# A change to a kernel

A Trainium2 kernel in Tile for eight cores. Each change is traced through the code before it is run; then its result is given, and at the end why.

## The inputs

From the reference program:

~~~python
D_MODEL = 2048
BATCH = 1
SEQ = 256
DEPTH = 1
CHUNK = 64
MIX_WIDTH = D_MODEL
CONV_CH = MIX_WIDTH // 2
SSM_CH = MIX_WIDTH - CONV_CH
CONV_WIDTH = 31
SSM_GROUP_WIDTH = 16
SSM_GROUPS = SSM_CH // SSM_GROUP_WIDTH
SSM_STATE = 64
IN_COLS = 2 * CONV_CH + 2 * SSM_CH
N_GROUPS = 4
EXPERTS_PER_GROUP = 8
TOP_K = 2
D_EXPERT = 512
EPS = 1e-6
kernel_name = 'hymba_conformer_s5_hmoe_trunk'
~~~

The reference program's inputs, by name, type and shape, before any split over the cores:

~~~text
x: bfloat16 [1, 256, 2048]
c: bfloat16 [1, 2048]
w_ada: bfloat16 [1, 2048, 12288]
b_ada: bfloat16 [1, 12288]
norm1_g: bfloat16 [1, 2048]
w_in: bfloat16 [1, 2048, 4096]
conv_w: bfloat16 [1, 31, 1024]
conv_b: bfloat16 [1, 1024]
conv_ln_g: bfloat16 [1, 1024]
conv_ln_b: bfloat16 [1, 1024]
ssm_a_re: bfloat16 [1, 64, 64]
ssm_a_im: bfloat16 [1, 64, 64]
ssm_b_re: bfloat16 [1, 64, 64, 16]
ssm_b_im: bfloat16 [1, 64, 64, 16]
ssm_c_re: bfloat16 [1, 64, 16, 64]
ssm_c_im: bfloat16 [1, 64, 16, 64]
ssm_d: bfloat16 [1, 1024]
ssm_log_dt: bfloat16 [1, 64]
out_norm_conv_g: bfloat16 [1, 1024]
out_norm_ssm_g: bfloat16 [1, 1024]
w_out: bfloat16 [1, 2048, 2048]
norm2_g: bfloat16 [1, 2048]
router_group_w: bfloat16 [1, 2048, 4]
router_group_b: bfloat16 [1, 4]
router_expert_w: bfloat16 [1, 4, 2048, 8]
router_expert_b: bfloat16 [1, 4, 8]
exp_w_gate: bfloat16 [1, 4, 8, 2048, 512]
exp_w_up: bfloat16 [1, 4, 8, 2048, 512]
exp_w_down: bfloat16 [1, 4, 8, 512, 2048]
final_norm_g: bfloat16 [2048]
~~~

## The kernel

This version passes the check below. Parts that the changes do not touch are left out, as marked.

~~~python
import numpy as np
import ml_dtypes
import concourse.bass as bass
import concourse.tile as tile
from concourse import mybir
BF = mybir.dt.bfloat16
F32 = mybir.dt.float32
ALU = mybir.AluOpType
AF = mybir.ActivationFunctionType
AX = mybir.AxisListType
RG = [list(range(8))]
ALL8 = ("core_a", "core_b", "hbm")
EPS = 1e-6
MAGIC = 12582912.0
HOOK = None
def input_shard_spec():
    return {
        "conv_w": (None, None, ALL8),
        "conv_b": (None, ALL8),
        "conv_ln_g": (None, ALL8),
        "conv_ln_b": (None, ALL8),
        "ssm_a_re": (None, ALL8, None),
# ... lines 23 to 35 left out
def _const_table():
    q = np.arange(128)
    ident = np.eye(128)
# ... lines 39 to 42 left out
    iota = np.tile(np.arange(256)[None, :], (128, 1))
# ... lines 44 to 47 left out
    return np.concatenate(
        [ident, upper, ones, same_i, gmask, e2, e8, iota], axis=1
    ).astype(ml_dtypes.bfloat16)
def kernel(tc, ins, outs):
    nc = tc.nc
    V, S, T, G, SP = nc.vector, nc.scalar, nc.tensor, nc.gpsimd, nc.sync
    pid = nc.partition_id()
    out = outs[0]
    def dump(name, ap):
        if HOOK is not None:
            HOOK(nc, name, ap)
    stream = []
    def wload(o, i, depth=3):
        d = SP.dma_start(out=o, in_=i)
        if len(stream) >= depth:
            tc.add_manual_dep(
                d.ins,
                stream[-depth].ins.name,
                mybir.DependencyInfo(mybir.DependencyClass.Sync, mybir.DependencyReason.DATA),
                reason="stream window",
            )
        stream.append(d)
        return d
    with (
        tc.tile_pool(name="big", bufs=1) as big,
        tc.tile_pool(name="mo", bufs=1) as mo,
        tc.tile_pool(name="mid", bufs=1) as mid,
        tc.tile_pool(name="ps", bufs=1, space=bass.MemoryType.PSUM) as pp,
    ):
        K1 = 1024
        where = {}
        def put(pool, base, items):
            off = base
            for nm, kb in items:
                where[nm] = (pool, int(off))
                off += int(kb * 1024)
            return off
        put(big, 96.25 * K1, [("tab", 8), ("magT", 4), ("pa", 4), ("pb", 4), ("pc", 4), ("pd", 4), ("st1", 2), ("BT", 1), ("bb", 0.75)])
        put(big, 80 * K1, [("g2row", 1)])
        put(big, 64 * K1, [("rre", 4), ("rim", 4)])
        for a, b in (("rnd", "pa"), ("junk", "pb"), ("diag", "pc"), ("q1", "pa"), ("q2", "pb"), ("q3", "pc"), ("q4", "pd"), ("bm", "pd")):
            where[a] = where[b]
        put(mo, 0, [("wo", 8), ("Y", 16), ("XG", 8), ("LG", 2.5), ("dg", 8)])
        where["ypart"] = where["wo"]
        where["xg"] = where["dg"]
        put(mo, 8 * K1, [("sgm0", 2), ("sgm1", 2), ("hm0", 1), ("hm1", 1), ("hmT", 2), ("yE0", 2), ("yE1", 2), ("Sel", 1), ("SelW", 1), ("SWT", 1)])
        end = put(mo, 42.5 * K1, [("zp", 1.25), ("zz", 2), ("u", 1), ("gt", 1), ("sgt", 1), ("valB", 1), ("th", 1), ("yv", 1), ("gt2", 1), ("ys4", 1), ("yc2", 1), ("yhs", 1), ("yhc", 1), ("vr", 2)])
        end = max(end, put(mo, 42.5 * K1, [("t1", 2), ("t2", 2), ("x1T", 2), ("x1gT", 2), ("sqx", 2), ("x1gb", 1), ("x1gt", 1), ("x1t", 2), ("rB0", 1), ("rB1", 1), ("xoT", 1)]))
        end = max(end, put(mo, 42.5 * K1, [("ysl", 8), ("O", 8)]))
        end = put(mo, end, [("x1F", 2)])
        where["stq1"] = where["th"]
        where["stq0"] = where["valB"]
        where["x2"] = where["sgm0"]
        where["sq2"] = where["sgm1"]
        where["of"] = where["hm0"]
        def at(shape, dt, name):
            pool, off = where[name]
            return pool.tile(shape, dt, name=name, offset=off)
        def bank(i, shape, dt=F32, name=None):
            return pp.tile(shape, dt, tag=f"bank{i}", name=name or f"bank{i}")
        ct = mid.tile([46, 128], BF, name="ct")
        SP.dma_start(out=ct[0:16, :], in_=ins["c"][0].rearrange("(k p) -> k p", p=128))
        cst_d = nc.inline_tensor(_const_table(), name="cst_table")
        cst = mid.tile([128, 7 * 128 + 256], BF, name="cst")
        SP.dma_start(out=cst[:], in_=cst_d[:, :])
        ident, upper, ones, same_i, gmask, e2, e8 = [cst[:, 128 * i : 128 * (i + 1)] for i in range(7)]
        iota = cst[:, 896:1152]
        b6 = ins["b_ada"][0].rearrange("(m d) -> m d", m=6)
        ada6 = ins["w_ada"][0].rearrange("(k p) (m d) -> p k m d", p=128, m=6)
        def load_ada(m, kb):
            t = big.tile([128, 16, 256], BF, name=f"wada{m}", offset=int(kb * K1))
            for hh in range(2):
                wload(t[:, 8 * hh : 8 * hh + 8, :], ada6[:, 8 * hh : 8 * hh + 8, m, bass.ds(pid * 256, 256)])
            return t
        wada = [load_ada(0, 16)]
        for m in range(6):
            SP.dma_start(
                out=ct[16 + 2 * m : 18 + 2 * m, :],
                in_=b6[m, bass.ds(pid * 256, 256)].rearrange("(b c) -> b c", b=2),
            )
        SP.dma_start(out=ct[28:44, :], in_=ins["norm1_g"][0].rearrange("(k p) -> k p", p=128))
        SP.dma_start(out=ct[44:46, :], in_=ins["norm2_g"][0, bass.ds(pid * 256, 256)].rearrange("(b c) -> b c", b=2))
        wada += [load_ada(1, 24)]
        rt = mid.tile([45, 128], BF, name="rt")
        SP.dma_start(out=rt[0:31, :], in_=ins["conv_w"][0])
        for i, nm in enumerate(["conv_b", "conv_ln_g", "conv_ln_b", "out_norm_conv_g", "out_norm_ssm_g", "ssm_d"]):
            SP.dma_start(out=rt[31 + i : 32 + i, :], in_=ins[nm][:, :])
        SP.dma_start(out=rt[37:41, :], in_=ins["ssm_a_re"][0].rearrange("(b g) p -> b (g p)", b=4))
        SP.dma_start(out=rt[41:45, :], in_=ins["ssm_a_im"][0].rearrange("(b g) p -> b (g p)", b=4))
        ldr = mid.tile([1, 8], BF, name="ldr")
        SP.dma_start(out=ldr[:], in_=ins["ssm_log_dt"][:, :])
        xt = big.tile([128, 2, 2048], BF, name="xt", offset=64 * K1)
        xs = ins["x"][0].rearrange("(b p) d -> p b d", p=128)
        wload(xt[:, 0, :], xs[:, 0, :])
        bts = mid.tile([128, 2, 4, 16], BF, name="bts")
        cts = mid.tile([128, 2, 2, 64], BF, name="cts")
        for i, nm in enumerate(["ssm_b_re", "ssm_b_im"]):
            SP.dma_start(out=bts[:, i], in_=ins[nm][0].rearrange("(b g) p h -> (g p) b h", b=4))
        for i, nm in enumerate(["ssm_c_re", "ssm_c_im"]):
            SP.dma_start(out=cts[:, i, 0, :], in_=ins[nm][0].rearrange("g h p -> (g h) p"))
        wload(xt[:, 1, :], xs[:, 1, :])
        win = big.tile([128, 16, 4, 128], BF, name="win", offset=0)
        wi = ins["w_in"][0].rearrange("(k p) (f d) -> p k f d", p=128, f=4)
        for f in (2, 0, 1, 3):
            wload(win[:, :, f, :], wi[:, :, f, bass.ds(pid * 128, 128)])
        wada += [load_ada(m, 32 + 8 * (m - 2)) for m in range(2, 6)]
        wo = at([128, 16, 256], BF, "wo")
        wov = ins["w_out"][0].rearrange("(k p) c -> p k c", p=128)
        for hh in (1, 0):
            wload(wo[:, 8 * hh : 8 * hh + 8, :], wov[:, 8 * hh : 8 * hh + 8, bass.ds(pid * 256, 256)])
        fr = mid.tile([72, 2, 256], BF, name="fr")
        SP.dma_start(out=fr[64:72, 0, :], in_=ins["final_norm_g"][:].rearrange("(r c) -> r c", r=8))
        SP.dma_start(out=fr[64:72, 1, :], in_=b6[5].rearrange("(r c) -> r c", r=8))
        RWb = mid.tile([128, 2, 36], BF, name="RWb")
        SP.dma_start(out=RWb[:, :, 0:4], in_=ins["router_group_w"][0, bass.ds(pid * 256, 256), :].rearrange("(b p) g -> p b g", p=128))
        for g in range(4):
            SP.dma_start(
                out=RWb[:, :, 4 + 8 * g : 12 + 8 * g],
                in_=ins["router_expert_w"][0, g, bass.ds(pid * 256, 256), :].rearrange("(b p) e -> p b e", p=128),
            )
        brow = mid.tile([1, 36], BF, name="brow")
        SP.dma_start(out=brow[:, 0:4], in_=ins["router_group_b"][:, :])
        SP.dma_start(out=brow[:, 4:36], in_=ins["router_expert_b"][:, :, :].rearrange("o g e -> o (g e)"))
        xo = mid.tile([128, 2, 256], BF, name="xo")
        SP.dma_start(out=xo[:], in_=xs[:, :, bass.ds(pid * 256, 256)])
        nhalf = mid.tile([128, 1], F32, name="nhalf")
        G.memset(nhalf[:], -0.5)
        def rsq(o, i):
            G.tensor_tensor(o, i, nhalf[:].to_broadcast([128, i.shape[-1]]), ALU.pow)
        identf = mid.tile([128, 128], F32, name="identf")
        V.tensor_copy(identf[:], ident)
        onesf = mid.tile([128, 128], F32, name="onesf")
        V.memset(onesf[:], 1.0)
        samef = mid.tile([128, 128], F32, name="samef")
        V.tensor_copy(samef[:], same_i)
        e2f = mid.tile([80, 128], F32, name="e2f")
        V.tensor_copy(e2f[64:80, :], e2[64:80, :])
        ev1 = mid.tile([128, 8, 4], F32, name="ev1")
        EV = mid.tile([128, 512], F32, name="EV")
        ev2 = EV[0:8, :]
        evq = EV[32:40, :].rearrange("r (i t) -> r i t", i=2)
        evg2 = EV[64:80, 0:256]
        evk = EV[96:104, 0:36]
        evsh = mid.tile([128, 8, 2], F32, name="evsh")
        Y = at([128, 2, 8, 512], BF, "Y")
        XG = at([128, 8, 512], BF, "XG")
        LG = at([128, 8, 74], F32, "LG")
        x1F = at([128, 2, 256], F32, "x1F")
        cctx = tc.collective(
            replica_groups=RG,
            shared_outs=[ev1[:], ev2, evsh[:], evg2, evk, evq, Y[:], XG[:], LG[:], x1F[:]],
            sems=8,
        )
        cc = cctx.__enter__()
        def bcast(sem, pairs, acquire, **kw):
            inc = 0
            for o, i, pat in pairs:
                inc += cc.remote_dma_broadcast_einops(o, i, remote_sem=cc.sems[sem], repeat=pat, **kw)
            cc.wait_inc(cc.sems[sem], inc, acquire=acquire)
        psc = bank(7, [128, 16], BF, "psc")
        T.transpose(psc[:], ct[0:16, :], ident[0:16, 0:16])
        cT = mid.tile([128, 46], F32, name="cT")
        V.tensor_copy(cT[:, 0:16], psc[:])
        th16 = mid.tile([128, 16], F32, name="th16")
        S.activation(th16[:], cT[:, 0:16], AF.Tanh, scale=0.5)
        V.tensor_scalar(th16[:], th16[:], 0.5, 0.5, ALU.mult, ALU.add)
        V.tensor_mul(th16[:], th16[:], cT[:, 0:16])
        chl = mid.tile([128, 16, 2], BF, name="chl")
        V.tensor_copy(chl[:, :, 0], th16[:])
        V.tensor_sub(chl[:, :, 1], th16[:], chl[:, :, 0])
        def colmods(ps, m):
            for b in range(2):
                for k in range(16):
                    T.matmul(ps[:, b, :], wada[m][:, k, 128 * b : 128 * b + 128], chl[:, k, :], start=k == 0, stop=k == 15)
        mods = mid.tile([128, 5, 2], F32, name="mods")
        psm = bank(7, [128, 2, 2, 2], F32, "psm")
        for m in range(2):
            colmods(psm[:, m], m)
        psc2 = bank(6, [128, 46], BF, "psc2")
        T.transpose(psc2[:], ct[:], ident[0:46, 0:46])
        V.tensor_copy(cT[:, 16:46], psc2[:, 16:46])
        bcol = cT[:, 16:28].rearrange("p (m b) -> p m b", b=2)
        n2g = cT[:, 44:46]
        V.tensor_tensor(mods[:, 0:2], psm[:, :, :, 0], bcol[:, 0:2], ALU.add)
        V.tensor_tensor(mods[:, 0:2], mods[:, 0:2], psm[:, :, :, 1], ALU.add)
        bcast(0, [(ev1[:], mods[:, 0:2].rearrange("p m b -> p (m b)"), "R p f -> S p R f")], [ev1[:]])
        gs = mid.tile([128, 16], F32, name="gs")
        V.tensor_scalar(gs[:].rearrange("p (r b) -> p r b", b=2), ev1[:, :, 2:4], 1.0, None, ALU.add)
        V.tensor_mul(gs[:], gs[:], cT[:, 28:44])
        dump("ev1", ev1[:])
        ssx = mid.tile([128, 2], F32, name="ssx")
        junk = at([128, 2048], BF, "junk")
        for b in range(2):
            S.activation(junk[:], xt[:, b, :], AF.Square, accum_out=ssx[:, b : b + 1])
        V.tensor_scalar(ssx[:], ssx[:], 1.0 / 2048, EPS, ALU.mult, ALU.add)
        rsq(ssx[:], ssx[:])
        diag = at([128, 2, 128], F32, "diag")
        for b in range(2):
            V.tensor_scalar(diag[:, b, :], identf[:], ssx[:, b : b + 1], None, ALU.mult)
        psr = bank(6, [128, 256], F32, "psr")
        T.matmul(psr[:], onesf[:], diag[:].rearrange("p b t -> p (b t)"), start=True, stop=True)
        rb = mid.tile([128, 256], F32, name="rb")
        V.tensor_copy(rb[:], psr[:])
        xT = big.tile([128, 16, 256], BF, name="xT", offset=72 * K1)
        for k4 in range(4):
            pst = bank(4 + k4 % 2, [128, 4, 2, 128], BF, "pst")
            for kk in range(4):
                for b in range(2):
                    k = 4 * k4 + kk
                    T.transpose(pst[:, kk, b, :], xt[:, b, 128 * k : 128 * k + 128], ident)
            (V.tensor_copy if k4 % 2 else S.copy)(xT[:, 4 * k4 : 4 * k4 + 4, :], pst[:].rearrange("p k b t -> p k (b t)"))
        psq = bank(7, [128, 45], BF, "psq")
        T.transpose(psq[:], rt[:], ident[0:45, 0:45])
        pr_ = mid.tile([128, 45], F32, name="pr_")
        V.tensor_copy(pr_[:], psq[:])
        psl = bank(7, [128, 8], F32, "psl")
        T.matmul(psl[:], ones[0:1, :], ldr[:], start=True, stop=True)
        sm = mid.tile([128, 24, 4], F32, name="sm")
        ldt, dtv, lr, li, mag, f0, cs, sn, nr, ni, den, fre, fim, t0, t1, t2 = [sm[:, i, :] for i in range(16)]
        V.tensor_copy(ldt[0:64], psl[0:64, 0::2])
        V.tensor_copy(ldt[64:128], psl[64:128, 1::2])
        lr = pr_[:, 37:41]
        li = pr_[:, 41:45]
        S.activation(dtv, ldt, AF.Exp)
        V.tensor_mul(t0, lr, dtv)
        S.activation(mag, t0, AF.Exp)
        V.tensor_mul(t0, li, dtv)
        V.tensor_scalar(t0, t0, 1.0 / (2 * np.pi), None, ALU.mult)
        V.tensor_scalar(t1, t0, MAGIC, MAGIC, ALU.add, ALU.subtract)
        V.tensor_sub(f0, t0, t1)
        tab = at([128, 2, 4, 256], F32, "tab")
        for b in range(4):
            V.tensor_scalar(tab[:, 0, b, :], iota, f0[:, b : b + 1], 0.25, ALU.mult, ALU.add)
            V.tensor_scalar(tab[:, 1, b, :], iota, f0[:, b : b + 1], None, ALU.mult)
        tabf = tab[:].rearrange("p s b t -> p (s b t)")
        for hh in range(2):
            rnd = at([128, 1024], F32, "rnd")
            V.tensor_scalar(rnd[:], tabf[:, 1024 * hh : 1024 * hh + 1024], MAGIC, MAGIC, ALU.add, ALU.subtract)
            V.tensor_sub(tabf[:, 1024 * hh : 1024 * hh + 1024], tabf[:, 1024 * hh : 1024 * hh + 1024], rnd[:])
        S.activation(tabf, tabf, AF.Sin, scale=6.283185)
        cosT = tab[:, 0].rearrange("p b t -> p (b t)")
        sinT = tab[:, 1].rearrange("p b t -> p (b t)")
        magT = at([128, 4, 256], F32, "magT")
        for b in range(4):
            V.tensor_scalar(magT[:, b, :], onesf[:, 0:1].to_broadcast([128, 256]), mag[:, b : b + 1], None, ALU.mult)
            V.memset(magT[:, b, 0:1], 0.0)
        V.tensor_mul(nr, mag, tab[:, 0, :, 1])
        V.tensor_scalar(nr, nr, 1.0, None, ALU.subtract)
        V.tensor_mul(ni, mag, tab[:, 1, :, 1])
        V.tensor_mul(t0, lr, lr)
        V.tensor_mul(t1, li, li)
        V.tensor_add(den, t0, t1)
        V.reciprocal(den, den)
        V.tensor_mul(t0, nr, lr)
        V.tensor_mul(t1, ni, li)
        V.tensor_add(t0, t0, t1)
        V.tensor_mul(fre, t0, den)
        V.tensor_mul(t0, ni, lr)
        V.tensor_mul(t1, nr, li)
        V.tensor_sub(t0, t0, t1)
        V.tensor_mul(fim, t0, den)
        bb = at([128, 3, 4, 16], F32, "bb")
        def fb(ap):
            return ap.unsqueeze(2).to_broadcast([128, 4, 16])
        V.tensor_tensor(bb[:, 0], bts[:, 0], fb(fre), ALU.mult)
        V.tensor_tensor(bb[:, 2], bts[:, 1], fb(fim), ALU.mult)
        V.tensor_sub(bb[:, 0], bb[:, 0], bb[:, 2])
        V.tensor_tensor(bb[:, 1], bts[:, 1], fb(fre), ALU.mult)
        V.tensor_tensor(bb[:, 2], bts[:, 0], fb(fim), ALU.mult)
        V.tensor_add(bb[:, 1], bb[:, 1], bb[:, 2])
        gm4 = gmask.rearrange("p (b g h) -> p b g h", b=4, g=2)
        bm = at([128, 4, 2, 16], F32, "bm")
        BT = at([128, 2, 128], F32, "BT")
        for i in range(2):
            V.tensor_tensor(bm[:], bb[:, i].unsqueeze(2).to_broadcast([128, 4, 2, 16]), gm4, ALU.mult)
            psb = bank(7, [128, 128], F32, "psb")
            T.transpose(psb[:], bm[:].rearrange("p b g h -> p (b g h)"), identf[:])
            V.tensor_copy(BT[:, i, :], psb[:])
        V.tensor_copy(cts[:, :, 1, :], cts[:, :, 0, :])
        CT = mid.tile([128, 3, 128], F32, name="CT")
        for i in range(2):
            psb = bank(7, [128, 128], BF, "psb2")
            T.transpose(psb[:], cts[:, i].rearrange("p a q -> p (a q)"), ident)
            if i == 0:
                V.tensor_tensor(CT[:, i, :], psb[:], gmask, ALU.mult)
            else:
                V.scalar_tensor_tensor(CT[:, i, :], psb[:], -1.0, gmask, ALU.mult, ALU.mult)
        V.tensor_scalar(CT[:, 2, :], CT[:, 0, :], -1.0, None, ALU.mult)
        dg = at([128, 31, 128], BF, "dg")
        for k in range(31):
            V.tensor_scalar(dg[:, k, :], ident, pr_[:, k : k + 1], 0.5, ALU.mult, ALU.mult)
        zp = at([128, 2, 286], BF, "zp")
        V.memset(zp[:, :, 0:30], 0.0)
        gsc = mid.tile([128, 2], F32, name="gsc")
        V.tensor_scalar(gsc[:, 0:1], pr_[:, 34:35], 0.5, None, ALU.mult)
        V.tensor_scalar(gsc[:, 1:2], pr_[:, 35:36], 0.25, None, ALU.mult)
        hT = big.tile([128, 16, 2, 258], BF, name="hT", offset=80 * K1)
        hsh = hT[:, :, :, 256].rearrange("p (r b) a -> p r b a", b=2)
        V.tensor_copy(hsh[:, :, :, 0], ev1[:, :, 0:2])
        V.tensor_tensor(hsh[:, :, :, 1], ev1[:, :, 0:2], hsh[:, :, :, 0], ALU.subtract)
        psp = [bank(i, [128, 257], F32, f"psp{i}") for i in range(4)]
        def pmm(f, k):
            for a in range(2):
                T.matmul(psp[f][:], win[:, k, f, :], hT[:, k, a, 0:257], start=k == 0 and a == 0, stop=k == 15 and a == 1)
        for k in range(16):
            S.activation(hT[:, k, 0, 0:256], xT[:, k, :], AF.Copy, scale=gs[:, k : k + 1])
            V.scalar_tensor_tensor(hT[:, k, 1, 0:256], xT[:, k, :], gs[:, k : k + 1], hT[:, k, 0, 0:256], ALU.mult, ALU.subtract)
            for f in (2, 0):
                pmm(f, k)
        bp = mid.tile([128, 4], F32, name="bp")
        def pbias(f, scale=None):
            if scale is None:
                V.tensor_copy(bp[:, f : f + 1], psp[f][:, 256:257])
            else:
                V.tensor_scalar(bp[:, f : f + 1], psp[f][:, 256:257], scale, None, ALU.mult)
            return bp[:, f : f + 1]
        u = at([128, 256], F32, "u")
        V.tensor_tensor(u[:], psp[2][:, 0:256], rb[:], ALU.mult)
        V.tensor_scalar(u[:], u[:], pbias(2), None, ALU.add)
        dump("u", u[:])
        bu = [bank(4 + b, [128, 2, 256], F32, f"bu{b}") for b in range(4)]
        for i in range(2):
            for b in range(4):
                sl = slice(32 * b, 32 * b + 32)
                T.matmul(bu[b][:, i, :], BT[sl, i, :], u[sl, :], start=True, stop=True, tile_position=(32 * b, 0))
        for k in range(16):
            pmm(1, k)
        valB = at([128, 256], F32, "valB")
        V.tensor_tensor(valB[:], psp[0][:, 0:256], rb[:], ALU.mult)
        V.tensor_scalar(valB[:], valB[:], pbias(0), None, ALU.add)
        th = at([128, 256], F32, "th")
        V.tensor_tensor(th[:], psp[1][:, 0:256], rb[:], ALU.mult)
        S.activation(th[:], th[:], AF.Tanh, scale=0.5, bias=pbias(1, 0.5))
        V.scalar_tensor_tensor(valB[:], th[:], 1.0, valB[:], ALU.add, ALU.mult)
# ... lines 382 to 385 left out
        sgt = at([128, 256], F32, "sgt")
        V.tensor_tensor(sgt[:], psp[3][:, 0:256], rb[:], ALU.mult)
        S.activation(sgt[:], sgt[:], AF.Tanh, scale=0.5, bias=pbias(3, 0.5))
        psz = bank(0, [128, 256], F32, "psz")
# ... lines 390 to 392 left out
        zz = at([128, 2, 256], F32, "zz")
# ... lines 394 to 405 left out
        for b in range(4):
# ... lines 407 to 412 left out
            V.tensor_tensor(pd[:, cl], sinT[:, cl], br, ALU.mult)
            V.tensor_tensor(pc_[:, cl], pc_[:, cl], pd[:, cl], ALU.subtract)
        rre = at([128, 1024], F32, "rre")
        rim = at([128, 1024], F32, "rim")
        mgf = magT[:].rearrange("p b t -> p (b t)")
        V.tensor_tensor_scan(rre[:], mgf, pa[:], 0.0, ALU.mult, ALU.add)
        V.tensor_tensor_scan(rim[:], mgf, pc_[:], 0.0, ALU.mult, ALU.add)
# ... lines 420 to 424 left out
        psy = bank(1, [128, 256], F32, "psy")
        for n, (i, j) in enumerate(((0, 0), (1, 2), (2, 1), (3, 1))):
            for b in range(4):
                sl = slice(32 * b, 32 * b + 32)
                T.matmul(psy[sl, :], CT[:, j, sl], q[i][:, 256 * b : 256 * b + 256], start=n == 0, stop=n == 3, tile_position=(0, 32 * b))
        yv = at([128, 256], F32, "yv")
        V.scalar_tensor_tensor(yv[:], u[:], pr_[:, 36:37], psy[:], ALU.mult, ALU.add)
        dump("yv", yv[:])
        gt = at([128, 256], F32, "gt")
# ... lines 434 to 440 left out
        dump("ys", ys4[:])
        def send_half(i, y, hlname, sqname, sem):
            hl = at([128, 2, 256], BF, hlname)
            sq = at([128, 256], F32, sqname)
            S.activation(hl[:, 0, :], y[:], AF.Copy, scale=gsc[:, i : i + 1])
            V.scalar_tensor_tensor(hl[:, 1, :], y[:], gsc[:, i : i + 1], hl[:, 0, :], ALU.mult, ALU.subtract)
            S.activation(sq[:], y[:], AF.Square, scale=(0.5, 0.25)[i])
            ps = bank(3, [1, 256], F32, "psq2")
            T.matmul(ps[:], onesf[:, 0:1], sq[:], start=True, stop=True)
            st = at([1, 256], F32, f"stq{i}")
            V.tensor_copy(st[:], ps[:])
            bcast(
                sem,
                [(Y[:, i], hl[:].rearrange("p a t -> p (a t)"), "R p f -> S p R f"), (evq[:, i, :], st[:], "R p f -> S (R p) f")],
                [Y[:, i], evq[:, i, :]],
            )
        send_half(1, ys4, "yhs", "gt2", 2)
        psB = bank(2, [128, 512], F32, "psB")
        T.matmul(psB[:], onesf[0:8, :], ev2, start=True, stop=True)
        vr = at([128, 2, 256], F32, "vr")
        V.tensor_scalar(vr[:, 0, :], psB[:, 0:256], 1.0 / 1024, None, ALU.mult)
        V.tensor_tensor(zz[:, 0, :], zz[:, 0, :], vr[:, 0, :], ALU.subtract)
        V.tensor_tensor(vr[:, 0, :], vr[:, 0, :], vr[:, 0, :], ALU.mult)
        V.tensor_scalar(vr[:, 1, :], psB[:, 256:512], 1.0 / 1024, EPS, ALU.mult, ALU.add)
        V.tensor_tensor(vr[:, 1, :], vr[:, 1, :], vr[:, 0, :], ALU.subtract)
        rsq(vr[:, 1, :], vr[:, 1, :])
        V.tensor_tensor(zz[:, 0, :], zz[:, 0, :], vr[:, 1, :], ALU.mult)
        V.tensor_scalar(zz[:, 0, :], zz[:, 0, :], pr_[:, 32:33], pr_[:, 33:34], ALU.mult, ALU.add)
        S.activation(zz[:, 1, :], zz[:, 0, :], AF.Tanh, scale=0.5)
        yc2 = at([128, 256], F32, "yc2")
        V.scalar_tensor_tensor(yc2[:], zz[:, 1, :], 1.0, zz[:, 0, :], ALU.add, ALU.mult)
        dump("yc", yc2[:])
        send_half(0, yc2, "yhc", "gt2", 3)
        psm3 = bank(1, [128, 3, 2, 2], F32, "psm3")
        for m in range(3):
            colmods(psm3[:, m], 2 + m)
        V.tensor_tensor(mods[:, 2:5], psm3[:, :, :, 0], bcol[:, 2:5], ALU.add)
        V.tensor_tensor(mods[:, 2:5], mods[:, 2:5], psm3[:, :, :, 1], ALU.add)
        gate1, sh2, sc2 = [mods[:, 2 + i, :] for i in range(3)]
        psg2 = bank(0, [2, 256], F32, "psg2")
        for k in range(16):
            T.matmul(psg2[:], chl[:, k, :], wada[5][:, k, :], start=k == 0, stop=k == 15)
        g2row = at([2, 256], F32, "g2row")
        S.copy(g2row[:], psg2[:])
        g2c = mid.tile([128, 2], F32, name="g2c")
        V.scalar_tensor_tensor(g2c[:], sc2, 1.0, n2g, ALU.add, ALU.mult)
        RWf = mid.tile([128, 2, 36], F32, name="RWf")
        V.tensor_copy(RWf[:], RWb[:])
        psk = bank(0, [1, 36], F32, "psk")
        for c in range(2):
            T.matmul(psk[:], sh2[:, c : c + 1], RWf[:, c, :], start=c == 0, stop=c == 1)
        krow = mid.tile([1, 36], F32, name="krow")
        V.scalar_tensor_tensor(krow[:], brow[:], 0.125, psk[:], ALU.mult, ALU.add)
        bcast(
            4,
# ... lines 496 to 502 left out
        psf = bank(0, [128, 2, 256], F32, "psf")
        T.matmul(psf[:].rearrange("p m c -> p (m c)"), e8[64:72, :], fr[64:72].rearrange("r m c -> r (m c)"), start=True, stop=False, tile_position=(64, 0))
        T.matmul(psf[:, 1, :], e2f[64:80, :], evg2, start=False, stop=True, tile_position=(64, 0))
        gfg2 = mid.tile([128, 2, 256], F32, name="gfg2")
        S.copy(gfg2[:], psf[:])
        gfF, gate2F = gfg2[:, 0, :], gfg2[:, 1, :]
        psk2 = bank(0, [128, 36], F32, "psk2")
        T.matmul(psk2[:], onesf[96:104, :], evk, start=True, stop=True, tile_position=(96, 0))
        kB = mid.tile([128, 36], F32, name="kB")
        V.tensor_copy(kB[:], psk2[:])
        xoT = at([128, 2, 256], BF, "xoT")
        psx = bank(1, [128, 2, 2, 128], BF, "psx")
        for c in range(2):
            for b in range(2):
                T.transpose(psx[:, c, b, :], xo[:, b, 128 * c : 128 * c + 128], ident)
        V.tensor_copy(xoT[:], psx[:].rearrange("p c b t -> p c (b t)"))
        t12 = [None, None]
        for i in (1, 0):
            psB2 = bank(4 + i, [128, 256], F32, "psB2")
            T.matmul(psB2[:], onesf[32:40, :], evq[:, i, :], start=True, stop=True, tile_position=(32, 0))
            rB = at([128, 256], F32, f"rB{i}")
            V.tensor_scalar(rB[:], psB2[:], 1.0 / 1024, EPS, ALU.mult, ALU.add)
            rsq(rB[:], rB[:])
            acc = bank(2 + i, [128, 2, 256], F32, "acc")
            for c in range(2):
                for k in range(8):
                    for a in range(2):
                        T.matmul(acc[:, c, :], wo[:, 8 * i + k, 128 * c : 128 * c + 128], Y[:, i, k, 256 * a : 256 * a + 256], start=k == 0 and a == 0, stop=k == 7 and a == 1)
            t12[i] = at([128, 2, 256], F32, "t2" if i else "t1")
            V.tensor_tensor(t12[i][:], acc[:], rB[:].unsqueeze(1).to_broadcast([128, 2, 256]), ALU.mult)
        V.tensor_tensor(t12[0][:], t12[0][:], t12[1][:], ALU.add)
        x1T = at([128, 2, 256], F32, "x1T")
        x1gT = at([128, 2, 256], F32, "x1gT")
        sqx = at([128, 2, 256], F32, "sqx")
        x1gb = at([128, 2, 256], BF, "x1gb")
        for c in range(2):
            V.scalar_tensor_tensor(x1T[:, c, :], t12[0][:, c, :], gate1[:, c : c + 1], xoT[:, c, :], ALU.mult, ALU.add)
            V.tensor_scalar(x1gT[:, c, :], x1T[:, c, :], g2c[:, c : c + 1], None, ALU.mult)
            S.activation(x1gb[:, c, :], x1T[:, c, :], AF.Copy, scale=g2c[:, c : c + 1])
        S.activation(sqx[:], x1T[:], AF.Square)
        dump("x1T", x1T[:])
        pslg = bank(4, [128, 2, 37], F32, "pslg")
        for b in range(2):
            for c in range(2):
                T.matmul(pslg[:, b, 0:36], x1gT[:, c, 128 * b : 128 * b + 128], RWf[:, c, :], start=c == 0, stop=c == 1)
            for c in range(2):
                T.matmul(pslg[:, b, 36:37], sqx[:, c, 128 * b : 128 * b + 128], onesf[:, 0:1], start=c == 0, stop=c == 1)
        lgo = mid.tile([128, 74], F32, name="lgo")
        V.tensor_copy(lgo[:], pslg[:].rearrange("p b e -> p (b e)"))
        bcast(5, [(LG[:], lgo[:], "R p f -> S p R f")], [LG[:]])
        psxg = bank(5, [128, 2, 2, 128], BF, "psxg")
        for b in range(2):
            for c in range(2):
                T.transpose(psxg[:, b, c, :], x1gb[:, c, 128 * b : 128 * b + 128], ident)
        x1gt = at([128, 512], BF, "x1gt")
        S.copy(x1gt[:], psxg[:].rearrange("p b c t -> p (b c t)"))
        bcast(6, [(XG[:], x1gt[:], "R p f -> S p R f")], [XG[:]])
        psx1 = bank(6, [128, 2, 2, 128], F32, "psx1")
        for b in range(2):
            for c in range(2):
                T.transpose(psx1[:, b, c, :], x1T[:, c, 128 * b : 128 * b + 128], identf[:])
        x1t = at([128, 512], F32, "x1t")
        S.copy(x1t[:], psx1[:].rearrange("p b c t -> p (b c t)"))
        inc = cc.remote_dma_broadcast_einops(x1F[:].rearrange("p b c -> p (b c)"), x1t[:], remote_sem=cc.sems[7], rearrange="R (S i) f -> S (R i) f", sizes={"i": 16})
        cc.wait_inc(cc.sems[7], inc, acquire=[x1F[:]])
        cctx.__exit__(None, None, None)
        dump("x1F", x1F[:])
        wg, wu = {}, {}
        def load_gu(src, g, slot, nm):
            t = big.tile([128, 16, 512], BF, name=nm, offset=16 * K1 * slot)
            sv = src[0, g, 0].rearrange("(k p) f -> p k f", p=128)
            for qq in range(4):
                wload(t[:, 4 * qq : 4 * qq + 4, :], sv[:, 4 * qq : 4 * qq + 4, :])
            return t
# ... lines 577 to 584 left out
        lgs = mid.tile([128, 2, 37], F32, name="lgs")
        V.tensor_reduce(out=lgs[:].rearrange("p b e -> p (b e)"), in_=LG[:].rearrange("p r f -> p f r"), axis=AX.X, op=ALU.add)
        rs2 = mid.tile([128, 2], F32, name="rs2")
        V.tensor_scalar(rs2[:], lgs[:, :, 36], 1.0 / 2048, EPS, ALU.mult, ALU.add)
        rsq(rs2[:], rs2[:])
        lg = mid.tile([128, 2, 36], F32, name="lg")
# ... lines 591 to 593 left out
        sc = mid.tile([128, 2, 64], F32, name="sc")
        desc = mid.tile([128, 8], F32, name="desc")
        V.tensor_scalar(desc[:], iota[:, 0:8], -1.0, 9.0, ALU.mult, ALU.add)
        def first_max(v, n, mx, eq, key):
            V.tensor_reduce(out=mx, in_=v, axis=AX.X, op=ALU.max)
            V.tensor_tensor(eq, v, mx.to_broadcast([128, 2, n]), ALU.is_equal)
            V.tensor_tensor(eq, eq, desc[:, 0:n].unsqueeze(1).to_broadcast([128, 2, n]), ALU.mult)
            V.tensor_reduce(out=key, in_=eq, axis=AX.X, op=ALU.max)
            V.tensor_tensor(eq, eq, key.to_broadcast([128, 2, n]), ALU.is_equal)
# ... lines 603 to 609 left out
        V.tensor_reduce(out=gsum, in_=gexp, axis=AX.X, op=ALU.add)
        me = mid.tile([128, 2, 4, 8], F32, name="me")
        for b in range(2):
            V.tensor_tensor(me[:, b], lg[:, b, 4:36].rearrange("p (g e) -> p g e", g=4), gone[:, b].unsqueeze(2).to_broadcast([128, 4, 8]), ALU.mult)
        V.tensor_reduce(out=esel, in_=me[:].rearrange("p b g e -> p b e g"), axis=AX.X, op=ALU.add)
# ... lines 615 to 628 left out
        cw = mid.tile([128, 2, 4], F32, name="cw")
        mk = mid.tile([128, 2, 4], F32, name="mk")
        mkr = mid.tile([128, 2, 4], F32, name="mkr")
        mkb = mid.tile([128, 2, 4], BF, name="mkb")
# ... lines 633 to 636 left out
        NS = 64
# ... lines 638 to 641 left out
        pos = mid.tile([128, 2, 4], F32, name="pos")
# ... lines 643 to 664 left out
        SWT = at([128, 2, 2, 128], BF, "SWT")
# ... lines 666 to 693 left out
        O = at([128, 2, 2048], BF, "O")
        wdv = ins["exp_w_down"][0, :, 0].rearrange("g (k p) c -> p g k c", p=128)
        wd = []
        for j in range(4):
            t = big.tile([128, 4, 4, 512], BF, name=f"wd{j}", offset=16 * K1 * j)
# ... lines 699 to 740 left out
        ss3 = mid.tile([128, 2], F32, name="ss3")
# ... lines 742 to 747 left out
        rs3 = mid.tile([128, 2], F32, name="rs3")
        V.tensor_scalar(rs3[:], psv3[:], 1.0 / 2048, EPS, ALU.mult, ALU.add)
        rsq(rs3[:], rs3[:])
        of = at([128, 2, 256], BF, "of")
# ... lines 752 to 758 left out
        SP.dma_start(out=ov[:, 0, :], in_=O[:, 0, :])
        S.dma_start(out=ov[:, 1, :], in_=O[:, 1, :])
~~~

## The check

Each version is built for the chip and then run in the instruction-level simulator with its race detector on. The run must end, and the outputs must be finite and agree with the reference within bounds. A version can fail by a data race, a semaphore race, a deadlock, NaN or inf, wrong values, a read of memory that it has not written, or a refusal by the build. The simulator fills memory that was never written with NaN and refuses most reads of bytes that still belong to an earlier tile. Tile gives a tile its slot at its first write; tiles of one tag take their slots in the order in which the code first writes them, while other ready work may be reordered; a deadlock over slots is found when the kernel is built.

## Change 1, to the kernel above

~~~diff
--- before.py
+++ after.py
@@ -92,9 +92,10 @@
         where["xg"] = where["dg"]
         put(mo, 8 * K1, [("sgm0", 2), ("sgm1", 2), ("hm0", 1), ("hm1", 1), ("hmT", 2), ("yE0", 2), ("yE1", 2), ("Sel", 1), ("SelW", 1), ("SWT", 1)])
         end = put(mo, 42.5 * K1, [("zp", 1.25), ("zz", 2), ("u", 1), ("gt", 1), ("sgt", 1), ("valB", 1), ("th", 1), ("yv", 1), ("gt2", 1), ("ys4", 1), ("yc2", 1), ("yhs", 1), ("yhc", 1), ("vr", 2)])
-        end = max(end, put(mo, 42.5 * K1, [("t1", 2), ("t2", 2), ("x1T", 2), ("x1gT", 2), ("sqx", 2), ("x1gb", 1), ("x1gt", 1), ("x1t", 2), ("rB0", 1), ("rB1", 1), ("xoT", 1)]))
+        end = max(end, put(mo, 42.5 * K1, [("t1", 2), ("t2", 2), ("x1T", 2), ("x1gT", 2), ("sqx", 2), ("x1t", 2)]))
         end = max(end, put(mo, 42.5 * K1, [("ysl", 8), ("O", 8)]))
         end = put(mo, end, [("x1F", 2)])
+        put(mo, 34.5 * K1, [("rB0", 1), ("rB1", 1), ("rb0", 1), ("rb1", 1), ("xoT", 1), ("x1gb", 1), ("x1gt", 1)])
         where["stq1"] = where["th"]
         where["stq0"] = where["valB"]
         where["x2"] = where["sgm0"]
@@ -119,57 +120,68 @@
             for hh in range(2):
                 wload(t[:, 8 * hh : 8 * hh + 8, :], ada6[:, 8 * hh : 8 * hh + 8, m, bass.ds(pid * 256, 256)])
             return t
-        wada = [load_ada(0, 16)]
-        for m in range(6):
-            SP.dma_start(
-                out=ct[16 + 2 * m : 18 + 2 * m, :],
-                in_=b6[m, bass.ds(pid * 256, 256)].rearrange("(b c) -> b c", b=2),
-            )
-        SP.dma_start(out=ct[28:44, :], in_=ins["norm1_g"][0].rearrange("(k p) -> k p", p=128))
-        SP.dma_start(out=ct[44:46, :], in_=ins["norm2_g"][0, bass.ds(pid * 256, 256)].rearrange("(b c) -> b c", b=2))
-        wada += [load_ada(1, 24)]
         rt = mid.tile([45, 128], BF, name="rt")
-        SP.dma_start(out=rt[0:31, :], in_=ins["conv_w"][0])
-        for i, nm in enumerate(["conv_b", "conv_ln_g", "conv_ln_b", "out_norm_conv_g", "out_norm_ssm_g", "ssm_d"]):
-            SP.dma_start(out=rt[31 + i : 32 + i, :], in_=ins[nm][:, :])
-        SP.dma_start(out=rt[37:41, :], in_=ins["ssm_a_re"][0].rearrange("(b g) p -> b (g p)", b=4))
-        SP.dma_start(out=rt[41:45, :], in_=ins["ssm_a_im"][0].rearrange("(b g) p -> b (g p)", b=4))
         ldr = mid.tile([1, 8], BF, name="ldr")
-        SP.dma_start(out=ldr[:], in_=ins["ssm_log_dt"][:, :])
+        bts = mid.tile([128, 2, 4, 16], BF, name="bts")
+        cts = mid.tile([128, 2, 2, 64], BF, name="cts")
+        fr = mid.tile([72, 2, 256], BF, name="fr")
+        RWb = mid.tile([128, 2, 36], BF, name="RWb")
+        brow = mid.tile([1, 36], BF, name="brow")
+        xo = mid.tile([128, 2, 256], BF, name="xo")
         xt = big.tile([128, 2, 2048], BF, name="xt", offset=64 * K1)
         xs = ins["x"][0].rearrange("(b p) d -> p b d", p=128)
-        wload(xt[:, 0, :], xs[:, 0, :])
-        bts = mid.tile([128, 2, 4, 16], BF, name="bts")
-        cts = mid.tile([128, 2, 2, 64], BF, name="cts")
+        small = [
+            (ct[16:22, :], b6[:, bass.ds(pid * 256, 128)]),
+            (ct[22:28, :], b6[:, bass.ds(pid * 256 + 128, 128)]),
+            (ct[28:44, :], ins["norm1_g"][0].rearrange("(k p) -> k p", p=128)),
+            (ct[44:46, :], ins["norm2_g"][0, bass.ds(pid * 256, 256)].rearrange("(b c) -> b c", b=2)),
+            (rt[0:31, :], ins["conv_w"][0]),
+        ]
+        for i, nm in enumerate(["conv_b", "conv_ln_g", "conv_ln_b", "out_norm_conv_g", "out_norm_ssm_g", "ssm_d"]):
+            small.append((rt[31 + i : 32 + i, :], ins[nm][:, :]))
+        small += [
+            (rt[37:41, :], ins["ssm_a_re"][0].rearrange("(b g) p -> b (g p)", b=4)),
+            (rt[41:45, :], ins["ssm_a_im"][0].rearrange("(b g) p -> b (g p)", b=4)),
+            (ldr[:], ins["ssm_log_dt"][:, :]),
+        ]
         for i, nm in enumerate(["ssm_b_re", "ssm_b_im"]):
-            SP.dma_start(out=bts[:, i], in_=ins[nm][0].rearrange("(b g) p h -> (g p) b h", b=4))
+            small.append((bts[:, i], ins[nm][0].rearrange("(b g) p h -> (g p) b h", b=4)))
         for i, nm in enumerate(["ssm_c_re", "ssm_c_im"]):
-            SP.dma_start(out=cts[:, i, 0, :], in_=ins[nm][0].rearrange("g h p -> (g h) p"))
-        wload(xt[:, 1, :], xs[:, 1, :])
+            small.append((cts[:, i, 0, :], ins[nm][0].rearrange("g h p -> (g h) p")))
+        small += [
+            (fr[64:72, 0, :], ins["final_norm_g"][:].rearrange("(r c) -> r c", r=8)),
+            (fr[64:72, 1, :], b6[5].rearrange("(r c) -> r c", r=8)),
+            (RWb[:, :, 0:4], ins["router_group_w"][0, bass.ds(pid * 256, 256), :].rearrange("(b p) g -> p b g", p=128)),
+        ]
+        for g in range(4):
+            small.append((RWb[:, :, 4 + 8 * g : 12 + 8 * g], ins["router_expert_w"][0, g, bass.ds(pid * 256, 256), :].rearrange("(b p) e -> p b e", p=128)))
+        small += [
+            (brow[:, 0:4], ins["router_group_b"][:, :]),
+            (brow[:, 4:36], ins["router_expert_b"][:, :, :].rearrange("o g e -> o (g e)")),
+            (xo[:], xs[:, :, bass.ds(pid * 256, 256)]),
+        ]
+        def some_small(n):
+            for o, i in small[:n]:
+                SP.dma_start(out=o, in_=i)
+            del small[:n]
+        wada = [load_ada(0, 16), load_ada(1, 24)]
+        some_small(4)
+        for b in range(2):
+            for hh in range(2):
+                wload(xt[:, b, 1024 * hh : 1024 * hh + 1024], xs[:, b, 1024 * hh : 1024 * hh + 1024])
+                some_small(3)
         win = big.tile([128, 16, 4, 128], BF, name="win", offset=0)
         wi = ins["w_in"][0].rearrange("(k p) (f d) -> p k f d", p=128, f=4)
         for f in (2, 0, 1, 3):
-            wload(win[:, :, f, :], wi[:, :, f, bass.ds(pid * 128, 128)])
+            for hh in range(2):
+                wload(win[:, 8 * hh : 8 * hh + 8, f, :], wi[:, 8 * hh : 8 * hh + 8, f, bass.ds(pid * 128, 128)])
+                some_small(2)
         wada += [load_ada(m, 32 + 8 * (m - 2)) for m in range(2, 6)]
         wo = at([128, 16, 256], BF, "wo")
         wov = ins["w_out"][0].rearrange("(k p) c -> p k c", p=128)
         for hh in (1, 0):
             wload(wo[:, 8 * hh : 8 * hh + 8, :], wov[:, 8 * hh : 8 * hh + 8, bass.ds(pid * 256, 256)])
-        fr = mid.tile([72, 2, 256], BF, name="fr")
-        SP.dma_start(out=fr[64:72, 0, :], in_=ins["final_norm_g"][:].rearrange("(r c) -> r c", r=8))
-        SP.dma_start(out=fr[64:72, 1, :], in_=b6[5].rearrange("(r c) -> r c", r=8))
-        RWb = mid.tile([128, 2, 36], BF, name="RWb")
-        SP.dma_start(out=RWb[:, :, 0:4], in_=ins["router_group_w"][0, bass.ds(pid * 256, 256), :].rearrange("(b p) g -> p b g", p=128))
-        for g in range(4):
-            SP.dma_start(
-                out=RWb[:, :, 4 + 8 * g : 12 + 8 * g],
-                in_=ins["router_expert_w"][0, g, bass.ds(pid * 256, 256), :].rearrange("(b p) e -> p b e", p=128),
-            )
-        brow = mid.tile([1, 36], BF, name="brow")
-        SP.dma_start(out=brow[:, 0:4], in_=ins["router_group_b"][:, :])
-        SP.dma_start(out=brow[:, 4:36], in_=ins["router_expert_b"][:, :, :].rearrange("o g e -> o (g e)"))
-        xo = mid.tile([128, 2, 256], BF, name="xo")
-        SP.dma_start(out=xo[:], in_=xs[:, :, bass.ds(pid * 256, 256)])
+        some_small(len(small))
         nhalf = mid.tile([128, 1], F32, name="nhalf")
         G.memset(nhalf[:], -0.5)
         def rsq(o, i):
@@ -226,7 +238,7 @@
         psc2 = bank(6, [128, 46], BF, "psc2")
         T.transpose(psc2[:], ct[:], ident[0:46, 0:46])
         V.tensor_copy(cT[:, 16:46], psc2[:, 16:46])
-        bcol = cT[:, 16:28].rearrange("p (m b) -> p m b", b=2)
+        bcol = cT[:, 16:28].rearrange("p (b m) -> p m b", b=2)
         n2g = cT[:, 44:46]
         V.tensor_tensor(mods[:, 0:2], psm[:, :, :, 0], bcol[:, 0:2], ALU.add)
         V.tensor_tensor(mods[:, 0:2], mods[:, 0:2], psm[:, :, :, 1], ALU.add)
@@ -277,8 +289,8 @@
         V.tensor_sub(f0, t0, t1)
         tab = at([128, 2, 4, 256], F32, "tab")
         for b in range(4):
-            V.tensor_scalar(tab[:, 0, b, :], iota, f0[:, b : b + 1], 0.25, ALU.mult, ALU.add)
-            V.tensor_scalar(tab[:, 1, b, :], iota, f0[:, b : b + 1], None, ALU.mult)
+            G.tensor_scalar(tab[:, 0, b, :], iota, f0[:, b : b + 1], 0.25, ALU.mult, ALU.add)
+            G.tensor_scalar(tab[:, 1, b, :], iota, f0[:, b : b + 1], None, ALU.mult)
         tabf = tab[:].rearrange("p s b t -> p (s b t)")
         for hh in range(2):
             rnd = at([128, 1024], F32, "rnd")
@@ -289,8 +301,8 @@
         sinT = tab[:, 1].rearrange("p b t -> p (b t)")
         magT = at([128, 4, 256], F32, "magT")
         for b in range(4):
-            V.tensor_scalar(magT[:, b, :], onesf[:, 0:1].to_broadcast([128, 256]), mag[:, b : b + 1], None, ALU.mult)
-            V.memset(magT[:, b, 0:1], 0.0)
+            G.tensor_scalar(magT[:, b, :], onesf[:, 0:1].to_broadcast([128, 256]), mag[:, b : b + 1], None, ALU.mult)
+            G.memset(magT[:, b, 0:1], 0.0)
         V.tensor_mul(nr, mag, tab[:, 0, :, 1])
         V.tensor_scalar(nr, nr, 1.0, None, ALU.subtract)
         V.tensor_mul(ni, mag, tab[:, 1, :, 1])
@@ -335,7 +347,7 @@
         V.tensor_scalar(CT[:, 2, :], CT[:, 0, :], -1.0, None, ALU.mult)
         dg = at([128, 31, 128], BF, "dg")
         for k in range(31):
-            V.tensor_scalar(dg[:, k, :], ident, pr_[:, k : k + 1], 0.5, ALU.mult, ALU.mult)
+            (G if k % 2 else V).tensor_scalar(dg[:, k, :], ident, pr_[:, k : k + 1], 0.5, ALU.mult, ALU.mult)
         zp = at([128, 2, 286], BF, "zp")
         V.memset(zp[:, :, 0:30], 0.0)
         gsc = mid.tile([128, 2], F32, name="gsc")
@@ -455,16 +467,26 @@
                 [Y[:, i], evq[:, i, :]],
             )
         send_half(1, ys4, "yhs", "gt2", 2)
+        def row_stats(ps, lhs_rows, n, base):
+            for j in range(n):
+                T.matmul(ps[:, j : j + 1], lhs_rows[:, 128 * j : 128 * j + 128], onesf[base : base + 8, 0:1], start=True, stop=True, tile_position=(base, 0))
+        def spread(ps, dgt, vals, n):
+            V.tensor_tensor(dgt[:], identf[:].unsqueeze(1).to_broadcast([128, n, 128]), vals.unsqueeze(2).to_broadcast([128, n, 128]), ALU.mult)
+            T.matmul(ps[:], onesf[:], dgt[:].rearrange("p a t -> p (a t)"), start=True, stop=True)
+        psn1 = bank(2, [128, 4], F32, "psn1")
+        row_stats(psn1, ev2, 4, 0)
+        ms = mid.tile([128, 4], F32, name="ms")
+        msq = mid.tile([128, 2], F32, name="msq")
+        V.tensor_scalar(ms[:], psn1[:], 1.0 / 1024, None, ALU.mult)
+        V.tensor_mul(msq[:], ms[:, 0:2], ms[:, 0:2])
+        V.scalar_tensor_tensor(msq[:], ms[:, 2:4], EPS, msq[:], ALU.add, ALU.subtract)
+        rsq(ms[:, 2:4], msq[:])
+        V.scalar_tensor_tensor(ms[:, 0:2], ms[:, 0:2], -1.0, ms[:, 2:4], ALU.mult, ALU.mult)
+        dgm = at([128, 4, 128], F32, "vr")
         psB = bank(2, [128, 512], F32, "psB")
-        T.matmul(psB[:], onesf[0:8, :], ev2, start=True, stop=True)
-        vr = at([128, 2, 256], F32, "vr")
-        V.tensor_scalar(vr[:, 0, :], psB[:, 0:256], 1.0 / 1024, None, ALU.mult)
-        V.tensor_tensor(zz[:, 0, :], zz[:, 0, :], vr[:, 0, :], ALU.subtract)
-        V.tensor_tensor(vr[:, 0, :], vr[:, 0, :], vr[:, 0, :], ALU.mult)
-        V.tensor_scalar(vr[:, 1, :], psB[:, 256:512], 1.0 / 1024, EPS, ALU.mult, ALU.add)
-        V.tensor_tensor(vr[:, 1, :], vr[:, 1, :], vr[:, 0, :], ALU.subtract)
-        rsq(vr[:, 1, :], vr[:, 1, :])
-        V.tensor_tensor(zz[:, 0, :], zz[:, 0, :], vr[:, 1, :], ALU.mult)
+        spread(psB, dgm, ms[:], 4)
+        V.tensor_tensor(zz[:, 0, :], zz[:, 0, :], psB[:, 256:512], ALU.mult)
+        V.tensor_tensor(zz[:, 0, :], zz[:, 0, :], psB[:, 0:256], ALU.add)
         V.tensor_scalar(zz[:, 0, :], zz[:, 0, :], pr_[:, 32:33], pr_[:, 33:34], ALU.mult, ALU.add)
         S.activation(zz[:, 1, :], zz[:, 0, :], AF.Tanh, scale=0.5)
         yc2 = at([128, 256], F32, "yc2")
@@ -518,11 +540,16 @@
         V.tensor_copy(xoT[:], psx[:].rearrange("p c b t -> p c (b t)"))
         t12 = [None, None]
         for i in (1, 0):
+            psn2 = bank(6, [128, 2], F32, "psn2")
+            row_stats(psn2, EV[32:40, 256 * i : 256 * i + 256], 2, 32)
+            rc = mid.tile([128, 2], F32, name=f"rc{i}")
+            V.tensor_scalar(rc[:], psn2[:], 1.0 / 1024, EPS, ALU.mult, ALU.add)
+            rsq(rc[:], rc[:])
             psB2 = bank(4 + i, [128, 256], F32, "psB2")
-            T.matmul(psB2[:], onesf[32:40, :], evq[:, i, :], start=True, stop=True, tile_position=(32, 0))
-            rB = at([128, 256], F32, f"rB{i}")
-            V.tensor_scalar(rB[:], psB2[:], 1.0 / 1024, EPS, ALU.mult, ALU.add)
-            rsq(rB[:], rB[:])
+            dgr = at([128, 2, 128], F32, f"rB{i}")
+            spread(psB2, dgr, rc[:], 2)
+            rB = at([128, 256], F32, f"rb{i}")
+            S.copy(rB[:], psB2[:])
             acc = bank(2 + i, [128, 2, 256], F32, "acc")
             for c in range(2):
                 for k in range(8):
~~~

### Trace

1. The hunks in order:
 - Placement: `rB0, rB1, xoT, x1gb, x1gt` leave the 42.5 KiB list of `mo`. With new `rb0, rb1` they go to 34.5 KiB, where `dg` and `xg` sit. `end` may shrink, so `x1F` moves.
 - Loads: small loads become a list drained by `some_small`; `ct` rows 16 to 27 change order; `xt` and `win` are split in halves; `wada[1]` is issued earlier.
 - `bcol`: the view becomes `(b m)`.
 - `tab`, `magT` and the odd `dg` taps move to GpSimd.
 - Conv layernorm: new `psn1` in bank 2, `ms`, `msq`, `dgm` on the bytes of `vr`, and `psB` with new contents.
 - Output norms: new `psn2` in bank 6, `rc{i}`, `dgr` on `rB{i}`, and `rB` on `rb{i}`.

2. Placement in bytes. `wo` 0–8, `Y` 8–24, `XG` 24–32, `LG` 32–34.5, `dg` 34.5–42.5 KiB. The new items are seven of 1 KiB: `rB0` 34.5, `rB1` 35.5, `rb0` 36.5, `rb1` 37.5, `xoT` 38.5, `x1gb` 39.5, `x1gt` 40.5, ending at 41.5. Shapes: `[128,2,128]` F32 is 1024 bytes, `[128,256]` F32 1024, `[128,2,256]` BF 1024, `[128,512]` BF 1024. Each fits, and none reaches `LG` or another shared output.

3. `end`. The first list sums to 16.25 KiB and ends at 58.75; the shortened second holds 12 and ends at 54.5; the third ends at 58.5. So `x1F` moves from 59.5 to 58.75, byte 60160, right after `vr` (56.75–58.75) and above `O` (50.5–58.5). Could a peer's write into `x1F` hit a live tile? Nothing in the lists lies in 58.75–60.75. All cores run the same placement, so the address agrees. The pool shrinks by 0.75 KiB; new `mid` tiles are four of a few bytes per partition.

4. Does `dg` still live when `xoT`, `dgr` or `rB` is first written? `dg` is read by the convolution, whose lines are left out, but `send_half(0, yc2, ...)` consumes its product earlier in the code than `xoT = at(...)`. A tile gets its slot at first write after the overlapping tile's release, and `dg`'s readers all precede in code. No cycle: the convolution waits for nothing in the part with the output norms.

5. `x1gt` is the source of `bcast(6, ...)` and now shares bytes with `xg`, whose use is left out. Could `xg` overwrite it while the send still reads? The wait for sem 6 counts arrivals here, not departures, so it alone does not protect `x1gt`. The release of the tile depends on all its accessors, the broadcast included. The same mechanism already covered the former `x1t` at 54.5–56.5, on the send sources `yhs` and `yhc`. Nothing printed bypasses it.

6. `t1`, `t2`, `x1T`, `x1gT`, `sqx` keep 42.5 to 52.5; `x1t` moves to 52.5–54.5, over `gt2`, `ys4`, `yc2`. Those are read by `send_half`, earlier than `x1t`, and are not live after it.

7. The list `small`: 5 + 6 + 3 + 2 + 2 + 3 + 4 + 3 = 28 entries. `some_small(4)` takes both bias blocks and both norm rows. The four `xt` halves take 3 each, reaching 16. The eight `win` halves take 2 each: the first, third and sixth leave 10, 6 and 0. The last call gets 0. Every entry is issued once; `small[:n]` is copied before `del small[:n]`.

8. Coverage of reads. `ct`: 0–16, 16–22, 22–28, 28–44, 44–46, all 46 rows read by the `psc2` transpose. `rt`: 0–31, 31–36 singly, 37–41, 41–45. `RWb` columns 0–4 and 4–36; `brow` 0–36; `fr` rows 64–72, the only ones read. `cts[:, :, 1, :]` still comes from the copy. `xs` is defined before `small` uses it.

9. Bias order. `ct[16:22]` holds m = 0..5 of the first 128 columns, `ct[22:28]` the second. Column 16 + 6b + m is exactly `"p (b m) -> p m b"`; m=1, b=1 is column 23, row 1 of the second load. At pid 7 the second slice is 1920..2047, in bounds.

10. Halves: `xt[:, b, 0:1024]` and `1024:2048`; `win[:, 0:8, f]` and `8:16`. The source slices match. `wload` makes each load wait for the third before it, always an earlier load on the same SP queue. That earlier load never needs a later one, so no cycle forms.

11. GpSimd operands: `iota`, `f0`, `onesf`, `mag`, `ident`, `pr_` and the outputs are all SBUF tiles, so the rule in the Trainium skill's GPSIMD page that it has no PSUM access is met. `magT[:, b, 0:1]` is memset after the multiply of the same row b. Each Q7 core serves its own 16 partitions in both, so no cross-core read arises. VectorE reads `tab` afterwards, and Tile orders the two engines. Taps 0, 2, ..., 30 on VectorE and 1, ..., 29 on GpSimd fill all 31.

12. `row_stats(psn1, ev2, 4, 0)`: j=0 uses `ev2[:, 0:128]` as the stationary operand with 8 ones, giving `[128,1]`, the sum for tokens 0–127. j=1 does tokens 128–255; j=2, 3 the squares. Does `start=True` at j=1 wipe column 0? The Trainium skill's PSUM page says that flag clears bits, not data; nothing accumulates later, so all four columns stay. K=8 at base 0 agrees with `tile_position=(0, 0)`.

13. Arithmetic: `ms[:,0:2]` = mean, `ms[:,2:4]` = E[z²], `msq` = (E[z²]+EPS) − mean², the old variance. `rsq` writes 1/std to `ms[:,2:4]`; its broadcast width is `i.shape[-1]` = 2. Then `ms[:,0:2]` = −mean/std. `spread` builds dgt[k,a,t] = δ(k,t)·vals[k,a]; ones transposed times it gives vals[t,a] on every partition. `psB[:,0:256]` is −mean/std in token order and `256:512` is 1/std. zz·(1/std) − mean/std matches the removed lines.

14. Shapes: `dgm` `[128,4,128]` F32 is 2048 bytes, the 2 KiB of `vr`. The matmul has 512 fp32 columns, one bank. VectorE takes one PSUM input beside `zz`.

15. Bank 2 up to `acc`: `psp2`, `pss`, `psn1`, `psB`, `acc` in that code order. `psn1` is freed by the `ms` scaling, which does not need `psB`; `psB` by the two `zz` operations, before `acc` of i=0. No slot cycle.

16. Output norms. `EV[32:40, 256*i : 256*i+256]` is `evq[:, i, :]`, the bytes acquired in `send_half`. Stationary and moving rows both start at 32, with `tile_position=(32, 0)`. `rc` is (mean square + EPS)^−½; `spread` writes 256 columns of bank 4 or 5; `S.copy` moves them to `rb{i}`, and `rB` multiplies `acc` as before.

17. Bank 6: `psr`, `bu2`, `psn2` (i=1), `psn2` (i=0), `psx1`. `bu2` is consumed by the scans, before this loop. The first `psn2` is freed by its `rc`. Matmuls from different row tiles are not in flight there together: `row_stats` uses one row tile, and the neighbours are separated by slot releases.

18. Weighing: algebra, row coverage, bytes and banks all close. The riskiest new access is the write of `xg` over `x1gt`'s bytes while its broadcast may still read; the release depending on every accessor closes it. Next is GpSimd's `tensor_scalar` with a pointer scalar and an immediate: its operands are in SBUF, though the Trainium skill does not list that form for GpSimd. The forecast is a pass.

Verdict before the run: it passes the check (chance of passing: 83 in 100).

### Result

The version passed the check.

## Why change 1 passed

A near version read memory that it had not written, or went out of bounds:

~~~text
concourse.bass_interp.WorkerFailure: Worker process crashed during simulation: 1 (exit code 1), 3 (exit code 1), 4 (exit code 1), 5 (exit code 1), 6 (exit code 1), 7 (exit code 1), 8 (exit code 1)
Worker 1 raised ValueError: ct_113: access pattern [[256, 6], [1, 256]] at element offset 2048, with 2-byte elements, spans bytes [0, 512) of each partition, counted from the tensor's first byte there, but the tensor's bytes there are [0, 256). On trn2 a run past the end does not wrap into the next partition: it lands on whatever is allocated after the tensor in the same one. Keep the access inside the tensor, or allocate one tensor that covers the whole range
[cut]
~~~

From that version to this one:

~~~diff
--- before.py
+++ after.py
@@ -132,5 +132,6 @@
         xs = ins["x"][0].rearrange("(b p) d -> p b d", p=128)
         small = [
-            (ct[16:28, :].rearrange("(m b) c -> m b c", b=2), b6[:, bass.ds(pid * 256, 256)].rearrange("m (b c) -> m b c", b=2)),
+            (ct[16:22, :], b6[:, bass.ds(pid * 256, 128)]),
+            (ct[22:28, :], b6[:, bass.ds(pid * 256 + 128, 128)]),
             (ct[28:44, :], ins["norm1_g"][0].rearrange("(k p) -> k p", p=128)),
             (ct[44:46, :], ins["norm2_g"][0, bass.ds(pid * 256, 256)].rearrange("(b c) -> b c", b=2)),
@@ -165,5 +166,5 @@
             del small[:n]
         wada = [load_ada(0, 16), load_ada(1, 24)]
-        some_small(3)
+        some_small(4)
         for b in range(2):
             for hh in range(2):
@@ -238,5 +239,5 @@
         T.transpose(psc2[:], ct[:], ident[0:46, 0:46])
         V.tensor_copy(cT[:, 16:46], psc2[:, 16:46])
-        bcol = cT[:, 16:28].rearrange("p (m b) -> p m b", b=2)
+        bcol = cT[:, 16:28].rearrange("p (b m) -> p m b", b=2)
         n2g = cT[:, 44:46]
         V.tensor_tensor(mods[:, 0:2], psm[:, :, :, 0], bcol[:, 0:2], ALU.add)
~~~

The place most easily broken is the loading of the 12 bias rows of `ct`. Two plain loads now do it: `(ct[16:22, :], b6[:, bass.ds(pid * 256, 128)])` and `(ct[22:28, :], b6[:, bass.ds(pid * 256 + 128, 128)])`. Each destination is 6 partitions with 128 elements per row, so its 256 bytes stay inside the partition.

The near version wrote `ct[16:28, :].rearrange("(m b) c -> m b c", b=2)`. Its `b` dimension steps a whole row, which was meant as a move to another partition. The message shows the result: `[[256, 6], [1, 256]]` at element offset 2048 (16 rows of 128). Rows of 256 elements span bytes [0, 512), where `ct` has [0, 256).

The deciding rule is in the message, and the Trainium skill's DMA page agrees: the partition comes from dim 0 alone, and later steps run on inside that partition's row.

The two loads change the row order to `16 + 6b + m`. The matching view `"p (b m) -> p m b"` keeps `bcol` right; the old `(m b)` view would have mixed the biases.

The new layernorm holds by algebra: `psB` carries −mean/std in columns 0–255 and 1/std in 256–511, so zz gets the same normalisation.

On a chip. No chip run of this version is shown, and a pass in the simulator leaves that open.

The trace in hindsight. Step 9 decided the bias rows, and steps 12 and 13 the new statistics. Step 17 is false twice. "Bank 6: `psr`, `bu2`" leaves out `psc2 = bank(6, ...)`, which comes before `psr`. "`bu2` is consumed by the scans" is wrong too: the scans read `mgf`, `pa[:]` and `pc_[:]`, so the `bu` tiles must be used up before them, in the loop that is partly left out. The conclusion about bank 6 survives both.

Steps 4 and 5 rested on left-out lines (the readers of `dg`, the use of `xg`). The pass settles, for the simulator, the doubts of step 18 about `x1gt` and the GpSimd `tensor_scalar`.

To carry over. When small DMA loads are merged, check that every non-leading dimension of the SBUF-side pattern stays inside one partition's row. If the rows are loaded in a new order, check that the later view of the transposed tile follows that order.
